# A change to a kernel

A Trainium2 kernel in raw Bass. Each change is traced through the code before it is run; then its result is given, and at the end why.

## The inputs

From the reference program:

~~~python
D_MODEL = 1024
BATCH = 1
SEQ = 512
DEPTH = 2
MLA_HEADS = 4
MLA_Q_RANK = 256
MLA_KV_RANK = 128
MLA_NOPE = 64
MLA_ROPE = 32
MLA_V = 64
MLA_Q_BLOCK = 128
SC_WIDTH = 256
SC_KERNEL = 3
CF_WIDTH = 256
CF_KERNEL = 31
GQ_HEADS = 4
GQ_KV_HEADS = 2
GQ_HEAD_DIM = 64
WINDOW = 128
BLOCK = 128
ROPE_THETA = 10000.0
N_EXPERTS = 16
EXPERT_FF = 1024
EC_CAPACITY_FACTOR = 2
LN_EPS = 1e-5
RMS_EPS = 1e-6
DEEPNORM_ALPHA = (2 * DEPTH) ** 0.25
DEEPNORM_BETA = (8 * DEPTH) ** -0.25
NEG_INF = -1e30
IN_SPLITS = (MLA_Q_RANK, MLA_KV_RANK, MLA_ROPE,
             SC_WIDTH, SC_WIDTH, SC_WIDTH,
             CF_WIDTH, CF_WIDTH,
             GQ_HEADS * GQ_HEAD_DIM, GQ_KV_HEADS * GQ_HEAD_DIM, GQ_KV_HEADS * GQ_HEAD_DIM)
D_IN = sum(IN_SPLITS)
D_MIX = MLA_HEADS * MLA_V + SC_WIDTH + CF_WIDTH + GQ_HEADS * GQ_HEAD_DIM
kernel_name = "hybrid_parallel_mla_conv_swa_ecmoe_encoder"
_drawn_inputs = setup_inputs
def setup_inputs(seed: int = 0) -> dict:
    key = jax.random.key(seed)
    ks = jax.random.split(key, 24)
    L = DEPTH
    x = jax.random.normal(ks[0], (BATCH, SEQ, D_MODEL), jnp.float32)
    offset = jax.random.randint(ks[1], (BATCH, 1), 0, 1024, dtype=jnp.int32)
    positions = (offset + jnp.arange(SEQ, dtype=jnp.int32)[None, :]).astype(jnp.int32)
    return {
        "x": x,
        "positions": positions,
        "w_in": _normal(ks[2], (L, D_MODEL, D_IN), D_MODEL ** -0.5),
        "q_norm_g": 1.0 + _normal(ks[3], (L, MLA_Q_RANK), 0.02),
        "w_uq": _normal(ks[4], (L, MLA_Q_RANK, MLA_HEADS * (MLA_NOPE + MLA_ROPE)), MLA_Q_RANK ** -0.5),
        "kv_norm_g": 1.0 + _normal(ks[5], (L, MLA_KV_RANK), 0.02),
        "w_ukv": _normal(ks[6], (L, MLA_KV_RANK, MLA_HEADS * (MLA_NOPE + MLA_V)), MLA_KV_RANK ** -0.5),
        "sconv_w": _normal(ks[7], (L, SC_KERNEL, SC_WIDTH), SC_KERNEL ** -0.5),
        "cconv_w": _normal(ks[8], (L, CF_KERNEL, CF_WIDTH), CF_KERNEL ** -0.5),
        "cconv_b": _normal(ks[9], (L, CF_WIDTH), 0.02),
        "cnorm_g": 1.0 + _normal(ks[10], (L, CF_WIDTH), 0.02),
        "cnorm_b": _normal(ks[11], (L, CF_WIDTH), 0.02),
        "sink": _normal(ks[12], (L, GQ_HEADS), 0.5),
        "w_out": _normal(ks[13], (L, D_MIX, D_MODEL), DEEPNORM_BETA * D_MIX ** -0.5),
        "ln1_g": 1.0 + _normal(ks[14], (L, D_MODEL), 0.02),
        "ln1_b": _normal(ks[15], (L, D_MODEL), 0.02),
        "w_router": _normal(ks[16], (L, D_MODEL, N_EXPERTS), D_MODEL ** -0.5),
        "b_router": _normal(ks[17], (L, N_EXPERTS), 0.01),
        "w_gate": _normal(ks[18], (L, N_EXPERTS, D_MODEL, EXPERT_FF), D_MODEL ** -0.5),
        "w_up": _normal(ks[19], (L, N_EXPERTS, D_MODEL, EXPERT_FF), D_MODEL ** -0.5),
        "w_down": _normal(ks[20], (L, N_EXPERTS, EXPERT_FF, D_MODEL), DEEPNORM_BETA * EXPERT_FF ** -0.5),
        "ln2_g": 1.0 + _normal(ks[21], (L, D_MODEL), 0.02),
        "ln2_b": _normal(ks[22], (L, D_MODEL), 0.02),
    }
def setup_inputs(seed=0):
    import zlib
    import numpy as np
    out = dict(_drawn_inputs(seed))
    spreads = {}
    factors = {'q_norm_g': 8.0,
     'kv_norm_g': 8.0,
     'cconv_b': 8.0,
     'cnorm_g': 8.0,
     'cnorm_b': 8.0,
     'sink': 29.314,
     'b_router': 8.0}
    for name, (base, spread) in spreads.items():
        noise = np.random.default_rng([zlib.crc32(name.encode()), seed]).standard_normal(out[name].shape)
        drawn = base * np.exp(spread * noise) if base else spread * noise
        out[name] = __import__('jax').numpy.asarray(drawn.astype(out[name].dtype))
    for name, factor in factors.items():
        out[name] = (out[name] * factor).astype(out[name].dtype)
    return out
~~~

## The kernel

This version passes the check below. Parts that the changes do not touch are left out, as marked.

~~~python
from contextlib import ExitStack
import concourse.bass as bass
import numpy as np
from concourse import mybir
F32 = mybir.dt.float32
F32R = mybir.dt.float32r
I32 = mybir.dt.int32
I16 = mybir.dt.int16
U32 = mybir.dt.uint32
ALU = mybir.AluOpType
ACT = mybir.ActivationFunctionType
AX_X = mybir.AxisListType.X
P = 128
DEPTH, D, S = 2, 1024, 512
KD = D // P
NT = S // P
# ... lines 17 to 24 left out
ALPHA = (2 * DEPTH) ** 0.25
MLA_SCALE = float(QK) ** -0.5
GQ_SCALE = float(GQ_D) ** -0.5
CF_G, CF_A, KV, GQK, QLAT, GQQ, GQV, KROPE, SC_C, SC_H, SC_B = 0, 2, 4, 5, 6, 8, 10, 11, 12, 14, 16
# ... lines 29 to 31 left out
N_SLOTS = 20
# ... lines 33 to 43 left out
def ring_loads():
# ... lines 45 to 47 left out
    place, count = {}, [0] * N_SLOTS
    for kind, n in order:
        slot = {"w": n, "wout": OUT_RAW[n % 4], "piece": TURN[n % TURNS]}[kind]
        count[slot] += 1
        place[kind, n] = (slot, count[slot])
    return order, place, count
# ... lines 54 to 83 left out
IDENT, ONES, ROT_A, ROT_D, BAND, FREQ = 0, P, 2 * P, 3 * P, 4 * P, 4 * P + 3 * P
TRI = FREQ + 1
N_CONST = TRI + P
# ... lines 87 to 91 left out
TILE_ORDER = (0, 2, 1, 3)
PLACE = (0, 2, 1, 3)
def bank_uses():
    order = []
    for place, t in enumerate(TILE_ORDER):
        for half in range(2):
            order.append((("xT", t, half), (4 + 2 * place + half) % 8))
# ... lines 99 to 121 left out
    place, count = {}, [0] * 8
    for name, bank in order:
        place[name] = (bank, count[bank])
        count[bank] += 1
    return place, count
USES, PER_LAYER = bank_uses()
def trunk(nc, x_in, positions, tokens, w_in, w_uq, w_ukv, w_router, params, w_out, ln1, ln2, w_moe,
          consts, iota, out):
    x1_rows = nc.dram_tensor("x1_rows", (S, D), F32, kind="Internal").ap()
    with ExitStack() as ctx:
        def sb(name, shape, dt=F32):
            return ctx.enter_context(nc.sbuf_tensor(name, shape, dt))
        def sem(name):
            return ctx.enter_context(nc.semaphore(name))
# ... lines 136 to 143 left out
        cst = sb("cst", [P, N_CONST])
# ... lines 145 to 149 left out
        X = sb("X", [P, NT, D])
# ... lines 151 to 163 left out
        ident = cst[:, IDENT:IDENT + P]
        ones = cst[:, ONES:ONES + P]
        rot_a = cst[:, ROT_A:ROT_A + P]
        rot_d = cst[:, ROT_D:ROT_D + P]
        band = cst[:, BAND:BAND + 3 * P]
        freq = cst[:, FREQ:FREQ + 1]
        tri = cst[:, TRI:TRI + P]
# ... lines 171 to 176 left out
        Xf = X[:].rearrange("p t f -> p (t f)")
# ... lines 178 to 213 left out
        G = cst[:, ONES:ONES + S]
# ... lines 215 to 221 left out
        w_gain = view(cst, ROT_A, 2, KD * N_EXP)
        w_sums = stat[:, 64:96].rearrange("p (w e) -> p w e", w=2)
        gt_sum = view(work, 9728, N_EXP)
        mean_part = view(w_up, 1216, NT, N_EXP)
        masks, counted = (view(work, 9472 + P * n, NT, 2 * N_EXP) for n in range(2))
        trig = view(work, 4096, 6, S)
        bn = stat[:, 0:48].rearrange("p (t k) -> p t k", k=12)
        mv = stat[:, 48:56].rearrange("p (t k) -> p t k", k=2)
        rstd = stat[:, 56:60]
        nmr = stat[:, 60:64]
        mx, nmx, rs, rinv = (stat[:, 64 + 16 * i:80 + 16 * i] for i in range(4))
        snk = stat[:, 128:144]
        halfgb = stat[:, 144:148]
        nsink, snk_arg = stat[:, 48:52], stat[:, 152:168]
        half_neg = stat[:, 148:149]
        lmax, lsum = rs[:, 0:4], rs[:, 4:8]
        slot_f = mx[:, 0:8]
        slot_gate = mx[:, 8:16]
        c_rms, c_ln = stat[:, 149:150], stat[:, 150:151]
        edge = stat[:, 151:152]
        banks = [ctx.enter_context(nc.psum_tensor(f"bank{i}", [P, 512], F32)) for i in range(8)]
        slot_full = [sem(f"slot_full{i}") for i in range(N_SLOTS)]
# ... lines 244 to 250 stand in the diff
            sem(n) for n in ("x_hi_ready", "w_hi_ready", "w_lo0_ready", "w_lo_ready", "w_last_ready"))
        wout_hi_ready, wout_lo_ready, mix_hi_ready, split_hi, split_ready = (
            sem(n) for n in ("wout_hi_ready", "wout_lo_ready", "mix_hi_ready", "split_hi", "split_ready"))
        small_ready = sem("small_ready")
        x_ready, x_stored, x_back = sem("x_ready"), sem("x_stored"), sem("x_back")
        angles_ready, sines_ready, trig_ready = sem("angles_ready"), sem("sines_ready"), sem("trig_ready")
        sconv_ready = sem("sconv_ready")
        cconv_ready, cdev_ready, csq_ready = sem("cconv_ready"), sem("cdev_ready"), sem("csq_ready")
        rnorm_ready, lat_ready, z_ready, th_ready, yc_ready = (
            sem(n) for n in ("rnorm_ready", "lat_ready", "z_ready", "th_ready", "yc_ready"))
        rope_parts, parts_begun = sem("rope_parts"), sem("parts_begun")
        dmax_ready, dexp_done, dp_ready, pvd_done = (
            sem(n) for n in ("dmax_ready", "dexp_done", "dp_ready", "pvd_done"))
        amax_ready, ap_ready, pva_done = sem("amax_ready"), sem("ap_ready"), sem("pva_done")
        var_ready, rstd_ready = sem("var_ready"), sem("rstd_ready")
        x1_ready, x1_stored, y_init = sem("x1_ready"), sem("x1_stored"), sem("y_init")
        nmr_ready, centred, gained, biased = (sem(n) for n in ("nmr_ready", "centred", "gained", "biased"))
        yd_out = sem("yd_out")
        w_gain_ready, edge_ready, gt_ready = (sem(n) for n in ("w_gain_ready", "edge_ready", "gt_ready"))
        lsub_ready, lexp_done, aff_ready, route_ready, tokens_in = (
            sem(n) for n in ("lsub_ready", "lexp_done", "aff_ready", "route_ready", "tokens_in"))
        masks_ready, onehot_ready, onehot_read = (sem(n) for n in ("masks_ready", "onehot_ready", "onehot_read"))
        cur_ready = sem("cur_ready")
        xs_full, consts_back = sem("xs_full"), sem("consts_back")
        g_ready = sem("g_ready")
        dve_step, act_step, pool_step = sem("dve_step"), sem("act_step"), sem("pool_step")
        passed = {e: sem(f"passed_{e}") for e in ("dve", "act", "pool", "pe")}
        def at(lay, per_layer, n):
            return lay * per_layer + n
# ... lines 280 to 287 left out
            eng.wait_ge(bank_free[bank], n)
        def before(eng, name, lay):
            bank, n = bank_count(name, lay, 1)
            eng.wait_ge(bank_free[bank], n)
        def B(name):
            return banks[USES[name][0]]
        def fullsem(name):
            return bank_full[USES[name][0]]
        def freesem(name):
            return bank_free[USES[name][0]]
        class Steps:
            def __init__(self, eng, s):
                self.eng, self.sem, self.n = eng, s, 0
            def did(self, ins):
                ins.then_inc(self.sem, 1)
                self.n += 1
            def wait(self):
                self.eng.wait_ge(self.sem, self.n)
            def restart(self):
                self.eng.drain()
                self.eng.sem_clear(self.sem)
                self.n = 0
        block = ctx.enter_context(nc.Block())
# ... lines 311 to 319 stand in the diff
                    slot, _ = LOADED[kind, n]
                    before_lay, count = freed_before(kind, n)
                    if lay + before_lay >= 0:
                        sp.wait_ge(freed, at(lay + before_lay, N_FREED, count))
                    if kind == "w":
                        sp.dma_start(ring[:, slot], w_in[lay, n]).then_inc(slot_full[slot], 16)
                    elif kind == "wout":
                        sp.dma_start(ring[:, slot], w_out[lay, n]).then_inc(slot_full[slot], 16)
                    else:
                        if n == 2:
                            sp.dma_start(ln1_gb, ln1[lay].partition_broadcast(P)).then_inc(ln1_in, 16)
                        sp.dma_start(slots(slot, JOINED),
                                     w_moe[lay, JOINED * n // PAIR_CHUNKS, n % (PAIR_CHUNKS // JOINED)])\
                            .then_inc(slot_full[slot], 16)
                sp.wait_ge(freed, at(lay, N_FREED, last_freed(LN2_SLOT)))
                sp.dma_start(ln2_gb, ln2[lay].partition_broadcast(P)).then_inc(ln2_in, 16)
        def loaded(eng, lay, kind, n):
            slot, nth = LOADED[kind, n]
            eng.wait_ge(slot_full[slot], 16 * (lay * LOADS_OF[slot] + nth))
        @block.tensor
        def _(pe):
            mm = nc.tensor.matmul
            def transposed(name, lay, src, n_blocks, retire=0):
                before(pe, name, lay)
                for c in range(n_blocks):
                    ins = nc.tensor.transpose(B(name)[:, c * P:(c + 1) * P], src[:, c * P:(c + 1) * P], ident)
# ... lines 346 to 352 stand in the diff
                pe.sem_inc(free, 1)
            for lay in range(DEPTH):
                for place, t in enumerate(TILE_ORDER):
                    if lay > 0 and place == 0:
                        pe.wait_ge(biased, at(lay, 1, 1))
                    if lay == 0:
                        pe.wait_ge(x_in_tile[t], 16)
                    for half in range(2):
                        if lay > 0 and place > 0:
                            pe.wait_ge(x_ready, at(lay, 6, 2 * place - 1 + (1 if t == 1 else half)))
                        transposed(("xT", t, half), lay, X[:, t, half * 512:half * 512 + 512], 4)
                def w_parts(n):
                    return [a.rearrange("p (c f) -> p c f", c=KD) for a in (w_hi[:, n % 2], w_lo[n])]
                HI_HI, HI_LO, LO_HI = (0, 0), (0, 1), (1, 0)
                def project(i, *passes):
                    n, fc = i // 2, i % 2
                    hi, lo = w_parts(n)
                    for w, x in passes:
                        first, last = (w, x) == HI_HI, (w, x) == LO_HI
                        if i >= 2 and fc == 0 and first:
                            pe.wait_ge(w_hi_ready, at(lay, IN_SLOTS, n + 1))
                        if i >= 2 and fc == 0 and last:
                            if n < IN_SLOTS - 1:
                                pe.wait_ge(w_lo_ready, at(lay, IN_SLOTS - 2, n))
                            else:
                                pe.wait_ge(w_last_ready, at(lay, 1, 1))
                        if first:
                            before(pe, ("in", i), lay)
                        for k in range(KD):
                            ins = mm(B(("in", i))[:, :], (hi, lo)[w][:, k, fc * P:(fc + 1) * P], (x_hi, x_lo)[x][:, k, :],
                                     start=(first and k == 0), stop=(last and k == KD - 1))
                            if fc == 0 and i > 0 and first and k == 0:
                                ins.then_inc(freed, 1)
                        if last:
                            ins.then_inc(fullsem(("in", i)), 1)
                pe.wait_ge(w_hi_ready, at(lay, IN_SLOTS, 1))
                pe.wait_ge(x_hi_ready, at(lay, 2 * NT, 2 * NT))
                for i in range(2):
                    project(i, HI_HI)
                for t in range(NT):
                    for half in range(2):
                        read_out(pe, ("xT", t, half), lay)
                for i in range(2):
                    project(i, HI_LO)
                pe.wait_ge(w_lo0_ready, at(lay, 1, 1))
                for i in range(2):
# ... lines 399 to 404 stand in the diff
                    mm(B(name)[rows, :], ident[rows, rows], cosines, start=True, stop=False)
                    mm(B(name)[rows, :], turn[rows, rows], sines, start=False, stop=True)\
                        .then_inc(fullsem(name), 1)
                def summed(name, parts):
                    before(pe, name, lay)
                    for n, part in enumerate(parts):
                        ins = mm(B(name)[:, :], ones, part, start=(n == 0), stop=(n == len(parts) - 1))
                    ins.then_inc(fullsem(name), 1)
                for i in range(2, SC_C):
                    project(i, HI_HI, HI_LO, LO_HI)
# ... lines 415 to 421 stand in the diff
                        read_out(pe, ("in", QLAT + 1), lay)
                        summed(("ssq", 1), sq_q)
                    if i == GQV:
                        for j in range(2):
                            at0 = 2 - 2 * j
                            roped(("ropeD", 1 + j), 2 + j, rot_d, d_parts[:, at0], d_parts[:, at0 + 1])
                read_out(pe, ("in", GQV), lay)
                transposed(("gvT",), lay, gv_turned, NT)
                r = slice(NOPE, QK)
                def window(n):
                    return max(n - 1, 0), min(n + 2, NT)
                def d_scores(n, h):
                    i = GQ_H * n + h
                    lo, hi = window(n)
                    rows = slice(64 * (h % 2), 64 * (h % 2) + 64)
                    before(pe, ("SD", i), lay)
                    mm(B(("SD", i))[:, 0:(hi - lo) * P], gq[rows, h // 2, n * P:(n + 1) * P],
                       gk[rows, lo * P:hi * P], start=True, stop=True).then_inc(fullsem(("SD", i)), 1)
                def d_turned(n, h, retire=0):
                    i = GQ_H * n + h
                    lo, hi = window(n)
                    pe.wait_ge(dp_ready, at(lay, NT * GQ_H, i + 1))
                    before(pe, ("TD", i), lay)
                    for kb in range(hi - lo):
                        ins = nc.tensor.transpose(B(("TD", i))[:, kb * P:(kb + 1) * P],
                                                  p_d[:, h, kb * P:(kb + 1) * P], ident)
# ... lines 448 to 563 left out
                for i in range(NT * MLA_H):
                    pe.wait_ge(ap_ready, at(lay, NT * MLA_H, i + 1))
                    before(pe, ("TA", i), lay)
                    for k in range(NT):
                        ins = nc.tensor.transpose(B(("TA", i))[:, k * P:(k + 1) * P],
                                                  p_a[:, i % 4, k * P:(k + 1) * P], ident)
# ... lines 570 to 575 left out
                def x1_turned(t):
                    for half in range(2):
                        read_out(pe, ("mix", t, half), lay)
                        transposed(("x1T", t, half), lay, X[:, t, half * 512:half * 512 + 512], 4)
# ... lines 580 to 588 left out
                def unread(times):
                    for i in range(times):
                        mm(B(("O", 0, 1))[:, :], ident, cos_d[:], start=True, stop=True)
                before(pe, ("logits",), lay)
                for t in range(NT):
                    for n in range(2):
                        name = ("mix", t, n)
                        before(pe, name, lay)
                        for number, k in enumerate(MIX_ORDER):
# ... lines 598 to 604 left out
                            rows, cols = slice(t * P, (t + 1) * P), slice(n * 512, (n + 1) * 512)
                            hi, lo = (a[k // 2].rearrange("p (c f) -> p c f", c=2)[:, k % 2, cols]
                                      for a in (wout_hi, wout_low))
                            ins = mm(B(name)[:, :], mix_hi[:, k, rows], hi, start=(number == 0), stop=False)
                            if t == 0 and n == 0 and number == 0:
                                ins.then_inc(freed, 1)
                            mm(B(name)[:, :], mix_hi[:, k, rows], lo, start=False, stop=False)
                            ins = mm(B(name)[:, :], mix_lo[:, k, rows], hi, start=False, stop=(number == 7))
# ... lines 613 to 630 left out
                for c in range(2):
                    ins = nc.tensor.transpose(B(("affT",))[0:64, c * P:(c + 1) * P],
                                              aff_tok[:, 2 * c:2 * c + 2, :].rearrange("p h e -> p (h e)"), ident)
# ... lines 634 to 637 left out
                nc.tensor.transpose(B(("edges",))[:, 0:32], edge[0:32].broadcast_to([32, P]), ident[0:32, 0:32])\
# ... lines 639 to 652 left out
                for half in range(2):
                    name = ("xsT", 0, half)
                    before(pe, name, lay)
                    for c in range(KD // 2):
                        k = half * (KD // 2) + c
                        for t in range(NT):
                            ins = mm(B(name)[:, c * P:(c + 1) * P], X[:, t, k * P:(k + 1) * P],
# ... lines 660 to 715 left out
                            w = chunk(2 * KD + n * (KD // 2) + q).rearrange("p (k e f) -> p k e f", k=2, e=2)
                            for i in range(2):
                                k = 2 * q + i
                                for e in range(2):
                                    ins = mm(B(("O", pair, n))[64 * e:64 * e + 64, :], hidT[:, k, 64 * e:64 * e + 64],
                                             w[:, i, e], start=(k == 0), stop=(k == KD - 1))
                                    if i == 0 and e == 0 and n + q > 0:
                                        ins.then_inc(freed, 1)
                            if (n, q) == (1, 1):
                                scattered(pair, 0)
                        ins.then_inc(fullsem(("O", pair, n)), 1)
                    full(pe, ("O", pair, 1), lay)
                    pe.sem_inc(freed, 1)
                    scattered(pair, 1)
        @block.vector
        def _(v):
            step = Steps(v, dve_step)
            did, wait = step.did, step.wait
            def hold(s, n):
                v.wait_ge(s, n)
                v.sem_inc(passed["dve"], 1)
            nc.vector.memset(half_neg, -0.5)
            nc.vector.memset(c_rms, RMS_EPS)
            nc.vector.memset(c_ln, LN_EPS).then_inc(small_ready, 1)
            def angles():
                v.wait_ge(pos_in, 16)
                v.wait_ge(consts_in, 16)
                pos, ang, turns = trig[:, 0], trig[:, 1], trig[:, 2]
                sin_arg, cos_arg = trig[:, 3], trig[:, 4]
                did(nc.vector.tensor_copy(pos, trig[:, 5].bitcast(I32)))
                wait()
                did(nc.vector.tensor_scalar(ang, pos, freq, None, ALU.mult))
                wait()
                for arg, quarter in ((sin_arg, 0.0), (cos_arg, 0.25)):
                    did(nc.vector.tensor_scalar(turns, ang, float(1 / (2 * np.pi)), quarter, ALU.mult, ALU.add))
                    wait()
                    did(nc.vector.tensor_scalar(turns, turns, ROUND, None, ALU.add))
                    wait()
                    did(nc.vector.tensor_scalar(turns, turns, ROUND, None, ALU.subtract))
                    wait()
                    src = ang
                    for c in (TWO_PI_1, TWO_PI_2, TWO_PI_3):
                        did(nc.vector.scalar_tensor_tensor(out=arg, in0=turns, scalar=-c, in1=src,
                                                           op0=ALU.mult, op1=ALU.add))
                        wait()
                        src = arg
                    did(nc.vector.tensor_scalar(arg, arg, 2 * np.pi * quarter, PI_BELOW, ALU.add, ALU.min))
                    wait()
                    nc.vector.tensor_scalar(arg, arg, -PI_BELOW, None, ALU.max).then_inc(angles_ready, 1)
                    wait()
                v.wait_ge(sines_ready, 2)
                every_second = [2 * (i % 16) for i in range(32)]
# ... lines 768 to 770 left out
            def half_stats(t, n):
                did(nc.vector.bn_stats(bn[:, t, 6 * n:6 * n + 6], X[:, t, n * 512:(n + 1) * 512]))
# ... lines 773 to 776 left out
            def layer_norm(lay, t, gains, second, done):
                k = 4 * second + t
                for n in range(2):
                    cols = slice(n * 512, (n + 1) * 512)
                    did(nc.vector.scalar_tensor_tensor(out=X[:, t, cols], in0=X[:, t, cols], scalar=mv[:, t, 0:1],
                                                       in1=gains[:, cols], op0=ALU.subtract, op1=ALU.mult))
                hold(rstd_ready, at(lay, 2 * NT, k + 1))
                for n in range(2):
                    cols = slice(n * 512, (n + 1) * 512)
                    v.wait_ge(dve_step, step.n - 1 + n)
                    nc.vector.scalar_tensor_tensor(out=X[:, t, cols], in0=X[:, t, cols], scalar=rstd[:, t:t + 1],
                                                   in1=gains[:, D + n * 512:D + (n + 1) * 512],
                                                   op0=ALU.mult, op1=ALU.add).then_inc(done, 1)
            for lay in range(DEPTH):
                step.restart()
                for place in (2, 0, 1, 3):
                    t = TILE_ORDER[place]
                    for half in range(2):
                        name = ("xT", t, half)
                        cols = (slice(4 * half, 4 * half + 4), slice(t * P, (t + 1) * P))
                        v.wait_ge(x_hi_ready, at(lay, 2 * NT, 2 * place + half + 1))
                        nc.vector.tensor_tensor(x_lo[:, cols[0], cols[1]],
                                                B(name)[:, :].rearrange("p (c f) -> p c f", c=4),
                                                x_hi[:, cols[0], cols[1]].bitcast(F32), ALU.subtract)\
                            .then_inc(freesem(name), 1)
                v.wait_ge(w_hi_ready, at(lay, IN_SLOTS, 1))
                nc.vector.tensor_tensor(w_lo[0], ring[:, 0], w_hi[:, 0].bitcast(F32), ALU.subtract)\
# ... lines 804 to 810 stand in the diff
                did(nc.vector.memset(u[:, :, 0:pad], 0.0))
                did(nc.vector.memset(u[:, :, pad + S:], 0.0))
                did(nc.vector.memset(prod[:, :, 0:1], 0.0))
                did(nc.vector.memset(prod[:, :, S + 1:], 0.0))
                for j in range(2):
                    read_out(v, ("in", CF_G + j), lay)
                    v.sem_inc(passed["dve"], 1)
                    full(v, ("in", CF_A + j), lay)
                    nc.vector.scalar_tensor_tensor(out=u[:, j, pad:pad + S], in0=mix[:, YC + j], scalar=1.0,
                                                   in1=B(("in", CF_A + j))[:, :], op0=ALU.add, op1=ALU.mult)\
                        .then_inc(freesem(("in", CF_A + j)), 1)
                hold(params_in, at(lay, 64, 64))
                for j in range(2):
                    read_out(v, ("in", CF_A + j), lay)
                for j in range(2):
                    before(v, ("conv", j), lay)
                wait()
                for j in range(2):
                    c = PAR["cconv"] + j * CF_K
                    did(nc.vector.tensor_scalar(B(("conv", j))[:, :], u[:, j, 0:S], par[:, c:c + 1], None, ALU.mult))
                def kv_scaled():
                    v.wait_ge(rnorm_ready, at(lay, 3, 1))
                    nc.vector.scalar_tensor_tensor(out=kvlat, in0=kvlat, scalar=par[:, PAR["kv_g"]:PAR["kv_g"] + 1],
# ... lines 834 to 840 left out
                def turned_parts(name, ready, cosines, sines, scale, parts, rows=slice(0, P)):
                    full(v, name, lay)
                    src = B(name)[rows, :]
                    nc.vector.scalar_tensor_tensor(out=parts[0], in0=src, scalar=scale, in1=cosines[rows, :],
                                                   op0=ALU.mult, op1=ALU.mult).then_inc(parts_begun, 1)
                    nc.vector.scalar_tensor_tensor(out=parts[1], in0=src, scalar=scale, in1=sines[rows, :],
# ... lines 847 to 995 left out
                if lay > 0:
                    hold(consts_back, 16 * lay)
# ... lines 998 to 1037 left out
                def scaled(t, n):
                    cols = slice(n * 512, (n + 1) * 512)
                    nc.vector.scalar_tensor_tensor(out=X[:, t, cols], in0=X[:, t, cols], scalar=rstd[:, t:t + 1],
                                                   in1=ln1_gb[:, D + n * 512:D + (n + 1) * 512],
                                                   op0=ALU.mult, op1=ALU.add).then_inc(x1_ready, 1)
                hold(x_back, at(lay, 16, 16))
                v.wait_ge(ln1_in, at(lay, 16, 16))
                v.sem_inc(passed["dve"], 1)
                for t in range(NT):
                    for n in range(2):
# ... lines 1048 to 1050 left out
                        nc.vector.scalar_tensor_tensor(out=X[:, t, cols], in0=X[:, t, cols], scalar=ALPHA,
# ... lines 1052 to 1057 left out
                    for n in range(2):
# ... lines 1059 to 1061 left out
                        did(nc.vector.scalar_tensor_tensor(out=X[:, t, cols], in0=X[:, t, cols], scalar=mv[:, t, 0:1],
                                                           in1=ln1_gb[:, cols], op0=ALU.subtract, op1=ALU.mult))
                    hold(rstd_ready, at(lay, 2 * NT, t + 1))
# ... lines 1065 to 1098 left out
                hold(lexp_done, at(lay, 1, 1))
# ... lines 1100 to 1140 left out
                if lay == 0:
                    hold(iota_in, 16)
                for pair in range(PAIRS):
                    if pair >= 2:
                        hold(onehot_read, at(lay, PAIRS - 1, pair - 1))
# ... lines 1146 to 1155 left out
                for e in range(2):
                    rows = slice(64 * e, 64 * e + 64)
                    did(nc.vector.tensor_copy(slot_gate[rows], found[rows, e:e + 34 * (PAIRS - 1) + 1:34]))
# ... lines 1159 to 1161 left out
                hold(y_init, at(lay, NT, NT))
                for pair in range(PAIRS):
# ... lines 1164 to 1176 left out
                    for n in range(2):
                        cols = slice(n * 512, (n + 1) * 512)
                        for t in range(NT):
                            name = ("Y", pair, n, t)
                            full(v, name, lay)
                            nc.vector.tensor_tensor(X[:, t, cols], X[:, t, cols], B(name)[:, :], ALU.add)\
# ... lines 1183 to 1189 left out
                                        v.wait_ge(ln2_in, at(lay, 16, 16))
                                        v.sem_inc(passed["dve"], 1)
                                        layer_norm(lay, 2, ln2_gb, 1, x_ready)
                                    variance(lay, t, 1)
                hold(gained, at(lay, 2, 2))
                nc.vector.tensor_tensor(X[:, 1], X[:, 1], ln2_gb[:, D:2 * D], ALU.add).then_inc(x_ready, 2)
                layer_norm(lay, NT - 1, ln2_gb, 1, x_ready)
        @block.scalar
        def _(ac):
            step = Steps(ac, act_step)
            did, wait = step.did, step.wait
            act = nc.scalar.activation
            ac.dma_start(trig[:, 5].bitcast(I32), positions.partition_broadcast(P)).then_inc(pos_in, 16)
            nc.scalar.preload_act_table(ACT.Sin)
            ac.wait_ge(small_ready, 1)
            for lay in range(DEPTH):
                step.restart()
                def arrived(i):
                    if i % 2 == 1 and 3 <= i < 2 * IN_SLOTS - 3:
                        w_high((i + 3) // 2)
                def w_high(n):
                    if n >= 2:
                        full(ac, ("in", 2 * n - 3), lay)
# ... lines 1213 to 1225 stand in the diff
                    act(sin_d[:], trig[:, 3], ACT.Sin).then_inc(sines_ready, 1)
                    ac.wait_ge(angles_ready, 2)
# ... lines 1228 to 1234 stand in the diff
                if lay > 0:
                    ac.dma_start(cst[:, ONES:ONES + S], consts[:, ONES:ONES + S]).then_inc(consts_back, 16)
                ac.dma_start(wr[:], w_router[lay].rearrange("(c p) f -> p c f", p=P)).then_inc(params_in, 16)
                def copy_out(name, dst, src=None, scale=1.0, frees=True):
                    if name[0] == "in":
                        arrived(name[1])
                    full(ac, name, lay)
                    ins = act(dst, B(name)[:, :] if src is None else src, ACT.Copy, scale=scale)
                    if frees:
                        ins.then_inc(freesem(name), 1)
                    return ins
                for j in range(2):
                    name = ("in", CF_G + j)
                    if j == 1:
                        w_high(2)
                    full(ac, name, lay)
                    act(mix[:, YC + j], B(name)[:, :], ACT.Tanh, scale=0.5).then_inc(freesem(name), 1)
                nc.scalar.preload_act_table_set("natural_log_exp_and_others")
                arrived(CF_A + 1)
                def inverse_root(name, dst, n, eps):
                    full(ac, name, lay)
                    act(dst, B(name)[:, :], ACT.Ln, scale=1.0 / n, bias=eps).then_inc(freesem(name), 1)
                    read_out(ac, name, lay)
# ... lines 1258 to 1262 left out
                for j in range(2):
                    name = ("in", QLAT + j)
# ... lines 1265 to 1366 left out
                    else:
                        a_exp(0)
                        a_exp(1)
                    d_values(n)
                    if n == 1:
                        for j in range(2):
                            ac.wait_ge(z_ready, at(lay, 2, 2))
                            act(csq[:, j], mix[:, YC + j], ACT.Tanh).then_inc(th_ready, 1)
                full(ac, ("in", N_IN - 1), lay)
                for i in range(NT * MLA_H):
                    if i + 2 < NT * MLA_H:
                        a_exp(i + 2)
                    a_turned(i)
                    if i in (0, 4):
                        wout_high(2 + i // 4)
                    if i == 1:
                        ac.wait_ge(yc_ready, at(lay, 2, 2))
                        mix_higher(0)
                    if i == 2:
                        for j in range(2):
                            read_out(ac, ("in", SC_B + j), lay)
                        mix_higher(1)
                    if i == 6:
# ... lines 1390 to 1396 stand in the diff
                mix_high(("YA", 1), YA + 1)
                def x1_turned(t):
                    for half in range(2):
                        name = ("x1T", t, half)
                        full(ac, name, lay)
                        act(x1T[:, 4 * half:4 * half + 4, t * P:(t + 1) * P],
                            B(name)[:, :].rearrange("p (c f) -> p c f", c=4), ACT.Copy).then_inc(freesem(name), 1)
                def x1_store(t):
                    ac.wait_ge(x1_ready, at(lay, 2 * NT, 2 * t + 2))
                    ac.dma_start(x1_rows[t * P:(t + 1) * P], X[:, t]).then_inc(x1_stored, 16)
                for t in range(NT):
                    x1_turned(t)
                    if t < NT - 1:
                        x1_store(t)
                ac.wait_ge(lsub_ready, at(lay, 1, 1))
                act(aff, aff, ACT.Exp).then_inc(lexp_done, 1)
                nc.scalar.preload_act_table(ACT.Silu)
                x1_store(NT - 1)
                for pair in range(PAIRS):
                    def quarter_copies(kind, dst):
                        for half in range(2):
                            full(ac, (kind, pair, half), lay)
                            act(dst[:, 4 * half:4 * half + 4, :].rearrange("p c f -> p (c f)"),
                                B((kind, pair, half))[:, :], ACT.Copy).then_inc(freesem((kind, pair, half)), 1)
                    quarter_copies("xsT", xsT)
                    if pair == 0:
                        ac.wait_ge(x1_stored, at(lay, 16 * NT, 16 * NT))
                        for t in range(NT):
                            act(X[:, t], X[:, t], ACT.Copy, scale=ALPHA).then_inc(y_init, 1)
                    for n in range(2):
                        full(ac, ("G", pair, n), lay)
                        act(hid[:, n * 512:(n + 1) * 512], B(("G", pair, n))[:, :], ACT.Silu)\
                            .then_inc(freesem(("G", pair, n)), 1)
                    quarter_copies("hT", hidT)
                    for n in range(2):
                        full(ac, ("O", pair, n), lay)
                        act(o_sb[:, n * 512:(n + 1) * 512], B(("O", pair, n))[:, :], ACT.Copy)\
                            .then_inc(freesem(("O", pair, n)), 1)
                for t in range(2):
# ... lines 1436 to 1442 stand in the diff
            step = Steps(g, pool_step)
            did, wait = step.did, step.wait
            tt = nc.gpsimd.tensor_tensor
# ... lines 1446 to 1454 stand in the diff
                nc.gpsimd.tensor_scalar(nmr[:, t:t + 1], mv[:, t, 0:1], rstd[:, t:t + 1], -1.0, ALU.mult, ALU.mult)\
                    .then_inc(nmr_ready, 1)
            def inverse_deviation(lay, t, second):
                hold(var_ready, at(lay, 2 * NT, 4 * second + t + 1))
                did(nc.gpsimd.tensor_scalar(rstd[:, t:t + 1], mv[:, t, 1:2], LN_EPS, None, ALU.add))
                wait()
                tt(rstd[:, t:t + 1], rstd[:, t:t + 1], half_neg, ALU.pow).then_inc(rstd_ready, 1)
            for lay in range(DEPTH):
                step.restart()
                def w_low(n):
                    hold(w_hi_ready, at(lay, IN_SLOTS, n + 1))
                    tt(w_lo[n], ring[:, n], w_hi[:, n % 2].bitcast(F32), ALU.subtract)\
                        .then_inc(w_lo_ready, 1)
                for n in range(1, IN_SLOTS - 1):
                    w_low(n)
                for t in range(NT):
                    inverse_deviation(lay, t, 0)
                hold(route_ready, at(lay, 1, 1))
                hold(x1_stored, at(lay, 16 * NT, 16 * NT))
                def gather(b, pair, count):
                    nc.gpsimd.tensor_copy(cur[:, b:b + 1], slot_i[:, pair:pair + 1]).then_inc(cur_ready, 1)
                    hold(cur_ready, count)
                    nc.gpsimd.indirect_dma_start(xs, None, x1_rows,
                                                 bass.IndirectOffsetOnAxis(ap=cur[:, b:b + 1], axis=0))\
                        .then_inc(xs_full, 16)
                for pair in range(1, PAIRS):
                    if pair > 1:
                        hold(fullsem(("xsT", pair - 1, 1)), bank_count(("xsT", pair - 1, 1), lay, 1)[1])
# ... lines 1483 to 1487 left out
                hold(centred, at(lay, 2, 1))
                tt(X[:, 0], X[:, 0], ln2_gb[:, 0:D], ALU.mult).then_inc(gained, 1)
# ... lines 1490 to 1492 left out
                hold(gained, at(lay, 2, 1))
                tt(X[:, 0], X[:, 0], ln2_gb[:, D:2 * D], ALU.add).then_inc(biased, 1)
                hold(centred, at(lay, 2, 2))
                tt(X[:, 1], X[:, 1], ln2_gb[:, 0:D], ALU.mult).then_inc(gained, 1)
                inverse_deviation(lay, 3, 1)
                hold(biased, at(lay, 1, 2))
                for place, t in enumerate(TILE_ORDER):
                    if place > 0:
                        hold(x_ready, at(lay, 6, 6 + 2 * place))
                    g.dma_start(out[t * P:(t + 1) * P], X[:, t]).then_inc(x_stored, 16)
def constants():
    c = np.zeros((P, N_CONST), np.float32)
    c[:, IDENT:IDENT + P] = np.eye(P, dtype=np.float32)
    c[:, ONES:ONES + P] = 1.0
    for at, block in ((ROT_A, ROPE), (ROT_D, GQ_D)):
# ... lines 1508 to 1520 left out
def lay_out(a):
# ... lines 1522 to 1526 left out
    w_in = np.zeros((DEPTH, D, IN_SLOTS * 256), np.float32)
    for i, own in ((CF_G, cf_g), (CF_A, cf_a), (KV, kv), (GQK, gq_k), (QLAT, q_lat), (GQQ, gq_q), (GQV, gq_v),
# ... lines 1529 to 1531 left out
    w_in = w_in.reshape(DEPTH, KD, P, IN_SLOTS, 256).transpose(0, 3, 2, 1, 4).reshape(DEPTH, IN_SLOTS, P, SLOT)
    ukv = a["w_ukv"].reshape(DEPTH, KV_RANK, MLA_H, 2, 64).transpose(0, 1, 3, 2, 4).reshape(DEPTH, KV_RANK, -1)
    uq = a["w_uq"].reshape(DEPTH, Q_RANK, MLA_H, QK)
    uq = np.concatenate([uq[..., :NOPE].reshape(DEPTH, Q_RANK, -1), uq[..., NOPE:].reshape(DEPTH, Q_RANK, -1)], axis=2)
    w_out = a["w_out"].reshape(DEPTH, D // P // 2, 2, P, D).transpose(0, 1, 3, 2, 4).reshape(DEPTH, -1, P, SLOT)
    def by_rows(w):
        return w.reshape(DEPTH, PAIRS, 2, KD, P, FF).transpose(0, 1, 3, 4, 2, 5).reshape(DEPTH, PAIRS, KD, P, SLOT)
    def by_halves(w):
        w = w.reshape(DEPTH, PAIRS, 2, KD // 2, 2, P, 2, D // 2).transpose(0, 1, 6, 3, 5, 4, 2, 7)
        return w.reshape(DEPTH, PAIRS, KD, P, SLOT)
    w_moe = np.concatenate([by_rows(a["w_gate"]), by_rows(a["w_up"]), by_halves(a["w_down"])], axis=2)
    w_moe = w_moe.reshape(DEPTH, PAIRS, PAIR_CHUNKS // JOINED, JOINED, P, SLOT).transpose(0, 1, 2, 4, 3, 5)
    w_moe = w_moe.reshape(DEPTH, PAIRS, PAIR_CHUNKS // JOINED, P, JOINED * SLOT)
    def on_partitions(v):
        n = v.shape[-1] // P
        return v.reshape(DEPTH, -1, n, P).transpose(0, 3, 2, 1).reshape(DEPTH, P, -1)
    def every(v):
        return np.broadcast_to(v[:, None, :], (DEPTH, P, v.shape[-1]))
# ... lines 1550 to 1553 left out
    return {
        "x_in": a["x"].reshape(S, D), "positions": a["positions"].reshape(S), "tokens": tokens, "w_in": w_in, "w_uq": uq,
        "w_ukv": ukv, "w_router": a["w_router"], "params": par, "w_out": w_out,
        "ln1": np.concatenate([a["ln1_g"], a["ln1_b"]], axis=1), "ln2": np.concatenate([a["ln2_g"], a["ln2_b"]], axis=1),
        "w_moe": w_moe, "consts": c, "iota": iota,
# ... lines 1559 to 1570 left out
~~~

## The check

Each version is built for the chip and then run in the instruction-level simulator with its race detector on. The run must end, and the outputs must be finite and agree with the reference within bounds. A version can fail by a data race, a semaphore race, a deadlock, NaN or inf, wrong values, a read of memory that it has not written, or a refusal by the build. The simulator fills memory that was never written with NaN and refuses most reads of bytes that still belong to an earlier tile.

## Change 1, to the kernel above

~~~diff
--- before.py
+++ after.py
@@ -244,7 +244,7 @@
         freed = sem("freed")
         bank_full = [sem(f"bank_full{i}") for i in range(8)]
         bank_free = [sem(f"bank_free{i}") for i in range(8)]
-        consts_in, iota_in, pos_in = sem("consts_in"), sem("iota_in"), sem("pos_in")
+        ident_in, consts_in, iota_in, pos_in = sem("ident_in"), sem("consts_in"), sem("iota_in"), sem("pos_in")
         x_in_tile = [sem(f"x_in{t}") for t in range(NT)]
         params_in, ln1_in, ln2_in = sem("params_in"), sem("ln1_in"), sem("ln2_in")
         x_hi_ready, w_hi_ready, w_lo0_ready, w_lo_ready, w_last_ready = (
@@ -311,9 +311,10 @@
         MIX_ORDER = (YC, YC + 1, YB, YB + 1, YD, YD + 1, YA, YA + 1)
         @block.sync
         def _(sp):
-            sp.dma_start(cst[:], consts).then_inc(consts_in, 16)
+            sp.dma_start(ident, consts[:, IDENT:IDENT + P]).then_inc(ident_in, 16)
             for t in TILE_ORDER:
                 sp.dma_start(X[:, t], x_in[t * P:(t + 1) * P]).then_inc(x_in_tile[t], 16)
+            sp.dma_start(cst[:, ONES:], consts[:, ONES:]).then_inc(consts_in, 16)
             sp.dma_start(slot_iota[:], iota).then_inc(iota_in, 16)
             for lay in range(DEPTH):
                 for kind, n in LOADS:
@@ -346,7 +347,7 @@
                     if c == 0 and retire:
                         ins.then_inc(freed, retire)
                 ins.then_inc(fullsem(name), 1)
-            pe.wait_ge(consts_in, 16)
+            pe.wait_ge(ident_in, 16)
             pe.sem_inc(x_ready, 6)
             pe.sem_inc(biased, 1)
             for free in bank_free:
@@ -399,6 +400,8 @@
                     project(i, LO_HI)
                 if lay > 0:
                     pe.wait_ge(consts_back, 16 * lay)
+                else:
+                    pe.wait_ge(consts_in, 16)
                 def roped(name, ready, turn, cosines, sines, rows=slice(0, P)):
                     pe.wait_ge(rope_parts, at(lay, 5, ready))
                     before(pe, name, lay)
@@ -415,7 +418,7 @@
                     if i == GQK:
                         read_out(pe, ("in", KV), lay)
                         summed(("ssq", 0), (sq_kv,))
-                    if i == QLAT:
+                    if i == QLAT + 1:
                         roped(("ropeD", 0), 1, rot_d, d_parts[:, 0], d_parts[:, 1])
                     if i == GQQ:
                         read_out(pe, ("in", QLAT), lay)
@@ -804,7 +807,8 @@
                     .then_inc(w_lo0_ready, 1)
                 if lay == 0:
                     angles()
-                hold(x_stored, at(lay, 16 * NT, 16 * NT))
+                if lay > 0:
+                    hold(x_stored, at(lay, 16 * NT, 0))
                 full(v, ("in", 0), lay)
                 v.sem_inc(passed["dve"], 1)
                 pad = CF_K // 2
@@ -1213,13 +1217,15 @@
                     loaded(ac, lay, "w", n)
                     act(w_hi[:, n % 2], ring[:, n], ACT.Copy).then_inc(w_hi_ready, 1)
                 for place, t in enumerate(TILE_ORDER):
-                    if place == 2:
+                    if lay > 0 and place == 2:
                         w_high(0)
                     for half in range(2):
                         name = ("xT", t, half)
                         full(ac, name, lay)
                         act(x_hi[:, 4 * half:4 * half + 4, t * P:(t + 1) * P],
                             B(name)[:, :].rearrange("p (c f) -> p c f", c=4), ACT.Copy).then_inc(x_hi_ready, 1)
+                if lay == 0:
+                    w_high(0)
                 w_high(1)
                 if lay == 0:
                     ac.wait_ge(angles_ready, 1)
@@ -1228,7 +1234,8 @@
                     act(cos_d[:], trig[:, 4], ACT.Sin).then_inc(sines_ready, 1)
                     ac.wait_ge(sines_ready, 2)
                 nc.scalar.preload_act_table_set("exp_and_others")
-                ac.wait_ge(x_stored, at(lay, 16 * NT, 16 * NT))
+                if lay > 0:
+                    ac.wait_ge(x_stored, at(lay, 16 * NT, 0))
                 ac.dma_start(par[:], params[lay]).then_inc(params_in, 16)
                 ac.dma_start(wq, w_uq[lay].rearrange("(c p) f -> p c f", p=P)).then_inc(params_in, 16)
                 ac.dma_start(wkv, w_ukv[lay]).then_inc(params_in, 16)
@@ -1390,7 +1397,8 @@
                         read_out(ac, ("YD", NT - 1), lay)
                         mix_higher(2)
                     if i == 9:
-                        ac.dma_start(X[:], out.rearrange("(t p) f -> p t f", p=P)).then_inc(x_back, 16)
+                        rows = x_in if lay == 0 else out
+                        ac.dma_start(X[:], rows.rearrange("(t p) f -> p t f", p=P)).then_inc(x_back, 16)
                         ac.dma_start(aff_tok[:, :, N_EXP:], tokens).then_inc(tokens_in, 16)
                     if i == 11:
                         mix_high(("YA", 0), YA)
@@ -1436,7 +1444,7 @@
                     ac.wait_ge(nmr_ready, at(lay, 2, t + 1))
                     act(X[:, t], X[:, t], ACT.Identity, scale=rstd[:, t:t + 1], bias=nmr[:, t:t + 1])\
                         .then_inc(centred, 1)
-            ac.wait_ge(x_stored, 16 * NT * (DEPTH + 1))
+            ac.wait_ge(x_stored, 16 * NT * DEPTH)
             ac.wait_ge(x1_stored, 16 * NT * DEPTH)
         @block.gpsimd
         def _(g):
@@ -1446,9 +1454,6 @@
             def hold(s, n):
                 g.wait_ge(s, n)
                 g.sem_inc(passed["pool"], 1)
-            for t in TILE_ORDER:
-                hold(x_in_tile[t], 16)
-                g.dma_start(out[t * P:(t + 1) * P], X[:, t]).then_inc(x_stored, 16)
             g.wait_ge(small_ready, 1)
             def mean_part(lay, t):
                 hold(rstd_ready, at(lay, 2 * NT, NT + t + 1))
~~~

### Trace

**Step 1. The hunks, in order.**
- 244: adds the semaphore `ident_in`.
- 311: the one `cst[:]` load splits into `ident` (columns 0:128) before the X tiles and `cst[:, ONES:]` (128:1025) after them.
- 347: the initial PE wait becomes `ident_in`.
- 399: in layer 0, PE waits `consts_in` after the projections of `i` 0 and 1.
- 415: `("ropeD", 0)` moves from after `project(6)` to after `project(7)`.
- 804: DVE skips `x_stored` in layer 0 and waits 64*lay afterwards.
- 1213: in layer 0, `w_high(0)` follows all eight x_hi copies.
- 1228: ACT skips or lowers the same `x_stored` wait before the `par`, `wq` and `wkv` loads.
- 1390: layer 0 reloads X from `x_in`.
- 1436: the final count becomes 64*DEPTH.
- 1446: the four Pool copies of X to `out`, with their holds, are removed.

**Step 2. Is every constant loaded before its first reader?**
The widths are ONES=128, ROT_A=256, ROT_D=384, BAND=512, FREQ=896, TRI=897, N_CONST=1025. The two loads cover 0:128 and 128:1025, disjoint and complete. The first PE instructions are the `xT` transposes, which read `ident` and `X[:, t]`; `pe.wait_ge(ident_in, 16)` and `pe.wait_ge(x_in_tile[t], 16)` stand in front.

The projections read only `w_hi`, `w_lo`, `x_hi` and `x_lo`. The first `ones` or `rot_d` operands come in `summed` and `roped`, after the new `pe.wait_ge(consts_in, 16)`. DVE's first constant is `freq` in `angles()`, behind its own `v.wait_ge(consts_in, 16)`. The two DMAs have separate semaphores, so no completion order between them is assumed: the Trainium skill's DMA page says completion is not FIFO per issuing engine. PE waits on both. A DVE or ACT read of `ident` would lack a direct wait; none is printed, and any that consumes PE output inherits `ident_in` through `bank_full`.

**Step 3. Does removing the `out` copies leave X unprotected?**
The removed waits are four Pool holds on `x_in_tile`, plus layer 0's `x_stored >= 64` on DVE and ACT. The old wait kept later writers off X bytes while the stores read them. Those stores are gone, so the remaining layer 0 readers of X are the PE transposes.

ACT runs `full(ac, name, lay)` for all eight `xT` names before it reaches `par[:]`, `wq` and `wkv`. Each `bank_full` increment sits on the last transpose of its half. The Trainium skill's TensorE page says matmuls complete in program order, and its PSUM page says an engine-attached update fires on completion. All eight halves are therefore read before the ACT loads issue, and the X loads landed before those transposes.

On DVE the first writes after the hunk are the memsets of `u` and `prod`, behind `full(v, ("in", 0), lay)`. PE finishes input 0 only after `x_hi_ready` reached 8, thus after every transpose. DVE is covered even if these views lie in X.

**Step 4. Does Pool now write too early?**
Pool begins with `w_low(1)`, which holds `w_hi_ready >= 2`. ACT raises that in `w_high(1)`, after the eight x_hi copies. `w_lo[1]` thus comes after all X reads. In layer 1 the old code already let `w_low(1)` run without any wait for Pool's asynchronous stores of X, so that path is not altered. `half_neg` still has `g.wait_ge(small_ready, 1)`. `passed["pool"]` loses four increments and `passed["dve"]` one; every printed use of `passed` is an increment, with no threshold to miss.

**Step 5. The counts of `x_stored`.**
Stores now come only at layer ends: 4*16 = 64 each. Layer 1's DVE and ACT waits are `at(1, 64, 0)` = 64, exactly all four layer 0 stores. The final wait is 128, the total. Could a layer 1 store help meet 64? Such a store follows DVE's and Pool's layer 1 normalisation, which depends on both waiters having gone on, so no.

**Step 6. The X reload.**
At `i == 9`, layer 0 reads `x_in`, which nothing writes, in the same [512, 1024] row form that `x_in[t * P:(t + 1) * P]` implies. The values equal the former copy in `out`. Layer 1 reads `out` after ACT has passed `x_stored >= 64`, so those DRAM writes have landed. Layer 1's stores to `out` come after `x_back` was consumed by `hold(x_back, 32)`. Readers of views over X before `i == 9` keep their old ordering, since the issue point did not move. Layer 0's stores no longer overwrite an initial copy.

**Step 7. Can the late `w_high(0)` make a cycle?**
Past its initial `small_ready` wait, ACT needs only the `xT` banks to reach it. With places 0 to 3 those banks are 4,5,6,7,0,1,2,3: eight distinct banks, each given its initial free increment. All transposes can run without waiting for DVE. ACT raises x_hi 1 to 8; DVE subtracts in order 2,0,1,3 and then waits `w_hi_ready >= 1`. ACT then runs `w_high(0)` and `w_high(1)`, whose loads do not depend on ACT progress. DVE goes to `angles()`, whose inputs are independent DMAs; ACT waits `angles_ready`, and DVE then waits `sines_ready`. The chain has no return edge.

**Step 8. The moved rotation.**
The PE order was in6, ropeD0, in7, in8; it is now in6, in7, ropeD0, in8. Could in7 need something after ropeD0? `project(7)` has n=3, fc=1, so it has no weight wait, only `before(pe, ("in", 7), lay)`. If in7 directly followed ropeD0 in one bank, that wait would never be met. The assignment lines 99 to 121 are left out, so this cannot be confirmed; the hunk leaves that table alone. `project(8)` needs `w_high(4)`, which waits for in5, already issued.

Does someone use full in7 as proof that `d_parts[:, 0:2]` was read? The printed reuse is for `("ropeD", 2)`, at0 = 0, whose parts come from in9. PE issues in9 after ropeD0, so full in9 still proves the read. `ready` stays 1, matching the first rope parts in each group of five. The ACT and DVE consumers of ropeD0 are not printed; a dependence of in7's bank on them remains unproved either way.

**Step 9. Legality and resources.**
One semaphore is added to roughly 120, below the 256 on the core, of which some are reserved. The split DMAs stay in fp32 on SP with 128 partitions. `rows` in the ACT block is an ordinary local name. No SBUF or PSUM allocation grows.

**Step 10. Weighing.**
No printed line gives a fault. The riskiest new accesses are the layer 0 `par`/`wq`/`wkv` writes without `x_stored`, closed by `full(ac, name, lay)` over all eight `xT` halves. The residual risk is a bank-order deadlock from the ropeD0 move in unseen lines. The forecast is a pass.

Verdict before the run: it passes the check (chance of passing: 84 in 100).

### Result

The version passed the check. It also gave the right result on a Trainium2 chip.

## Why change 1 passed

A near version failed with a semaphore race:

~~~text
SemaphoreRace: SP (I-57) increments semaphore 137:consts_in from 16 to 32 and is not ordered after PE (I-492)'s wait for it >= 16, which can be met by SP (I-52) (incremented it to 16) and also by this update: on hardware the wait may pass after either.
~~~

From that version to this one:

~~~diff
--- before.py
+++ after.py
@@ -245,5 +245,5 @@
         bank_full = [sem(f"bank_full{i}") for i in range(8)]
         bank_free = [sem(f"bank_free{i}") for i in range(8)]
-        consts_in, iota_in, pos_in = sem("consts_in"), sem("iota_in"), sem("pos_in")
+        ident_in, consts_in, iota_in, pos_in = sem("ident_in"), sem("consts_in"), sem("iota_in"), sem("pos_in")
         x_in_tile = [sem(f"x_in{t}") for t in range(NT)]
         params_in, ln1_in, ln2_in = sem("params_in"), sem("ln1_in"), sem("ln2_in")
@@ -312,5 +312,5 @@
         @block.sync
         def _(sp):
-            sp.dma_start(ident, consts[:, IDENT:IDENT + P]).then_inc(consts_in, 16)
+            sp.dma_start(ident, consts[:, IDENT:IDENT + P]).then_inc(ident_in, 16)
             for t in TILE_ORDER:
                 sp.dma_start(X[:, t], x_in[t * P:(t + 1) * P]).then_inc(x_in_tile[t], 16)
@@ -348,5 +348,5 @@
                         ins.then_inc(freed, retire)
                 ins.then_inc(fullsem(name), 1)
-            pe.wait_ge(consts_in, 16)
+            pe.wait_ge(ident_in, 16)
             pe.sem_inc(x_ready, 6)
             pe.sem_inc(biased, 1)
@@ -402,5 +402,5 @@
                     pe.wait_ge(consts_back, 16 * lay)
                 else:
-                    pe.wait_ge(consts_in, 32)
+                    pe.wait_ge(consts_in, 16)
                 def roped(name, ready, turn, cosines, sines, rows=slice(0, P)):
                     pe.wait_ge(rope_parts, at(lay, 5, ready))
@@ -743,5 +743,5 @@
             def angles():
                 v.wait_ge(pos_in, 16)
-                v.wait_ge(consts_in, 32)
+                v.wait_ge(consts_in, 16)
                 pos, ang, turns = trig[:, 0], trig[:, 1], trig[:, 2]
                 sin_arg, cos_arg = trig[:, 3], trig[:, 4]
~~~

The change splits one constants load into two DMAs from SP, `ident` first and `cst[:, ONES:]` after the X tiles. PE needs only the first for its transposes, so with one shared semaphore its first wait could be met by the other load's increments.

`sp.dma_start(ident, ...).then_inc(ident_in, 16)` with `pe.wait_ge(ident_in, 16)` prevents this. The second load alone raises `consts_in`, and its readers wait for 16: PE in layer 0 before the first `roped`, DVE in `angles()`.

In the near version both loads raised `consts_in`. PE waited for 16 first, then for 32, and `angles()` for 32. The message names the pair: PE (I-492)'s wait for 16 can be met by SP (I-52) and also by SP (I-57), which raises it from 16 to 32 and is not ordered after the wait. Likely I-52 is the `ident` load and I-57 the `cst[:, ONES:]` load.

The deciding rule is in the message and in the Trainium skill's DMA page. Two DMAs in flight on one semaphore can fill each other's count, because each engine adds its own share, and completion is not FIFO per issuing engine. Queue order on SP therefore does not order the second load's increments after the first load's.

The dropped layer 0 `x_stored` waits are harmless: the copies to `out` are gone, and `full(ac, name, lay)` puts ACT's later loads after all eight `xT` transposes.

The trace in hindsight. The forecast was right. Step 2 decided it: two DMAs, separate semaphores, no completion order assumed between them, and both waits present on PE. Step 3 closed the removed X waits and step 5 the new counts of 64 and 128.



Step 8 left the bank assignment and the ACT and DVE consumers of `("ropeD", 0)` open because those lines are left out. The clean run settles that the moved rotation causes no deadlock there. Step 2 also left open a DVE or ACT read of `ident` in left-out lines without a direct wait; the race detector reported none.

To carry over. When one DMA load is split in two and a consumer waits for only the first part, check that each part raises its own semaphore, or that the other part's increments are ordered after that wait or after the increments it counts, because otherwise they can meet a shared count whatever the issue order.
